# A change to a kernel

A Trainium2 kernel in raw Bass. Each change is traced through the code before it is run; then its result is given, and at the end why.

## The inputs

From the reference program:

~~~python
D_MODEL = 1024
BATCH = 1
SEQ = 1024
DEPTH = 1
N_HEADS = 8
HEAD_DIM = 64
ATT_WIDTH = N_HEADS * HEAD_DIM
PATTERNS = ((128, 1), (512, 4), (2048, 16))
SSM_GROUPS = 16
SSM_GROUP_CH = 16
SSM_WIDTH = SSM_GROUPS * SSM_GROUP_CH
SSM_STATE = 64
D_FF = 2048
CONV_W = 3
IN_WIDTH = 3 * ATT_WIDTH + SSM_WIDTH + 2 * D_MODEL
EPS = 1e-6
NEG_INF = -1e30
CHUNK = 128
A_GROUPS = 8
A_WIDTH = 512
A_HEAD = A_WIDTH // A_GROUPS
B_WIDTH = 512
CONV_WIDTH = 3
C_WIDTH = 512
POOL_WINDOWS = (2, 4, 8, 16)
C_GROUP = C_WIDTH // len(POOL_WINDOWS)
IN_TOTAL = 3 * A_WIDTH + 4 * B_WIDTH + 2 * C_WIDTH + 3 * D_MODEL
RMS_EPS = 1e-6
LN_EPS = 1e-5
_first_inputs = second_inputs
_narrow_inputs = second_inputs
_drawn_inputs = setup_inputs
def setup_inputs(seed=0):
    out = dict(first_inputs(seed))
    for name, value in second_inputs(seed + 1).items():
        if name != "x":
            out[name + "_2"] = value
    return out
def setup_inputs(seed=0):
    import zlib
    import numpy as np
    out = dict(_drawn_inputs(seed))
    spreads = {}
    factors = {'g_mix': 8.0,
     'b_gate': 8.0,
     'a_re': 64.0,
     'a_im': 46.8,
     'log_dt': 55.544,
     'b_re': 64.0,
     'b_im': 57.88,
     'c_re': 64.0,
     'c_im': 58.752,
     'b_glu': 8.0,
     'g_ffn': 5.034,
     'b_conv': 7.328}
    for name, (base, spread) in spreads.items():
        noise = np.random.default_rng([zlib.crc32(name.encode()), seed]).standard_normal(out[name].shape)
        drawn = base * np.exp(spread * noise) if base else spread * noise
        out[name] = __import__('jax').numpy.asarray(drawn.astype(out[name].dtype))
    for name, factor in factors.items():
        out[name] = (out[name] * factor).astype(out[name].dtype)
    return out
~~~

## The kernel

This version passes the check below. Parts that the changes do not touch are left out, as marked.

~~~python
from contextlib import ExitStack, contextmanager
import numpy as np
import concourse.bass as bass
from concourse import mybir
ACT = mybir.ActivationFunctionType
ALU = mybir.AluOpType
F32 = mybir.dt.float32
F32R = mybir.dt.float32r
P = 128
T = 1024
D = 1024
KD = D // P
HALF = 512
NB = 256
HEADS, HD = 8, 64
ATT = HEADS * HD
KA = ATT // P
SSM = 256
# ... lines 19 to 26 stand in the diff
K2 = W2 // P
QB = T // P
WINDOWS = (2, 4, 8, 16)
RMS_EPS, LN_EPS = 1e-6, 1e-5
TWO_PI_PARTS = (6.28125, 4058 / 2**21, 2 * np.pi - 6.28125 - 4058 / 2**21)
ROUND = 1.5 * 2**23
MASKED = -1e30
N_US, N_GATE, N_QKV, N_PROJ, N_OUT, N_FFN = 0, 1, 9, 15, 19, 23
# ... lines 35 to 40 stand in the diff
              conv_b_2=4)
ROWS_B = dict(w_conv=48, g_final=8, norm_g_2=8, conv_w_2=12, pool_scale_2=4)
def places(rows):
    at, out = 0, {}
    for name, n in rows.items():
        out[name] = at
# ... lines 47 to 54 stand in the diff
    def __call__(self, ins):
        ins.then_inc(self.sem, 1)
# ... lines 57 to 59 left out
    def loop(self, trips, per):
        start = self.base + self.n
        with self.eng.Fori(0, trips) as i:
            self.base, self.n = i * per + start, 0
            yield i
            assert self.n == per, (self.n, per)
        self.base, self.n = start + trips * per, 0
def constants():
    p, x = np.arange(P)[:, None], np.arange(T)[None, :]
    delta = p + (T - P) - x
    count = ((delta >= 0) & (delta <= 128)).astype(np.float64)
# ... lines 71 to 87 stand in the diff
    ctx = ExitStack()
    with ctx:
        base = -(-nc.sbuf_base // 32) * 32
        kib = 1024
        def at(name, shape, offset, dt=F32):
            return nc.alloc_sbuf_tensor_at(name, shape, dt, offset=base + offset)
# ... lines 94 to 101 left out
        CONST = 144 * kib
        spot = [CONST]
        def keep(name, shape, dt=F32):
            n = int(np.prod(shape[1:])) * 4
            t = at(name, shape, spot[0], dt)
            spot[0] += -(-n // 32) * 32
            return t
        ident = keep("ident", [P, P])
        ones = keep("ones", [P, P])
        cols_a = keep("cols_a", [P, P])
        cols_b = keep("cols_b", [P, P])
        mod = keep("mod", [P, 48])
        eps_rms = keep("eps_rms", [P, 1])
# ... lines 115 to 131 stand in the diff
        ln_g = keep("ln_g", [P, W2])
        ln_b = keep("ln_b", [P, W2])
        bs_row = keep("bs_row", [P, K2, P])
        w_pool = keep("w_pool", [P, 4, P])
        inv = keep("inv", [P, 4, 16])
        bn = keep("bn", [P, QB, 6])
        bn_mv = keep("bn_mv", [P, QB, 2])
        ln_rstd = keep("ln_rstd", [P, QB])
# ... lines 140 to 146 stand in the diff
        h_t = at("h_t", [P, KD, T], 160 * kib)
        ada_w = at("ada_w", [P, N_ADA_EARLY, KD, NB], 0)
# ... lines 149 to 155 left out
        nrm = at("nrm", [P, 2, T], 104 * kib)
# ... lines 157 to 169 stand in the diff
        k_ll = at("k_ll", [P, 2, T], 16 * kib, F32R)
# ... lines 171 to 173 left out
        bias = at("bias", [P, 2, T], 52 * kib)
# ... lines 175 to 181 left out
        ys_h = at("ys_h", [P, 2, T], 168 * kib, F32R)
        ys_l = at("ys_l", [P, 2, T], 176 * kib, F32R)
# ... lines 184 to 204 left out
        ps = ctx.enter_context(nc.psum_tensor("ps", [P, 4, T], F32))
# ... lines 206 to 215 stand in the diff
            ah_ready a_ready xb_read bc_read bz_read bg_read bp_ready bh_ready b_ready xc_read pooled
            pool_done cz_read cp_ready ch_ready sa_ready pa_read sb_ready pb_read mb_ready sc_ready pc_read
            mc_ready m2_high m2_ready s5_in dt_ready lrdt_ready angle_ready turn_ready mod2_ready passed
# ... lines 219 to 223 left out
        gate_out, gate_back = pair("gate_out"), pair("gate_back")
        h_back, x2_back, row_out = pair("h_back"), pair("x2_back"), pair("row_out")
        ada0_in, x2_out = pair("ada0_in", N_ADA_EARLY // 2), pair("x2_out")
        at_a, n_a = places(ROWS_A)
        at_b, n_b = places(ROWS_B)
        assert n_a == P
        def col_a(name, j=0, n=1):
            return cols_a[:, at_a[name] + j:at_a[name] + j + n]
# ... lines 232 to 236 left out
        def slot(i):
            return ps[:, i, :]
# ... lines 239 to 261 left out
                sp.sem_inc(s["passed"], 1)
# ... lines 263 to 280 left out
                    sp.sem_inc(s["passed"], 1)
# ... lines 282 to 323 left out
                        sp.sem_inc(s["passed"], 1)
# ... lines 325 to 385 left out
            def split(n, k, landed, before=None, kc=KD, landed_ssm=None, place=None):
                src = raw[:, k] if place is None else place
                pool.wait_ge(w_in_[k], landed)
                if landed_ssm:
                    pool.wait_ge(ws_in[k], landed_ssm)
                if before is not None:
                    pool.wait_ge(s["gemm"], before)
                pool.sem_inc(s["passed"], 1)
                for half, done in enumerate((s["w_half"], s["w_split"])):
                    c = slice(half * kc // 2, (half + 1) * kc // 2)
                    nc.gpsimd.tensor_scalar(w_h[:, k, c, :], src[:, c, :], 1.0, None, ALU.mult).then_inc(s["w_high"], 1)
                    pool.wait_ge(s["w_high"], 2 * n + half + 1)
                    nc.gpsimd.tensor_tensor(w_l[:, k, c, :], src[:, c, :],
                                            w_h[:, k, c, :].bitcast(F32), ALU.subtract).then_inc(done, 1)
# ... lines 400 to 411 left out
            stage_step = Steps(pool, s["staged"])
# ... lines 413 to 451 left out
        def _(pe):
# ... lines 453 to 465 left out
            def product_pair(slots, k, kc, high, low, ready, base=0):
                for c in range(kc):
                    pe.wait_ge(ready, base + (c + 1))
                    for cg in range(2):
                        for th in range(2):
                            tok = slice(HALF * th, HALF * th + HALF)
                            for p, (w, x) in enumerate(((w_h, high), (w_h, low), (w_l, high))):
                                last = nc.tensor.matmul(slot(slots[cg])[:, tok], w[:, k, c, P * cg:P * cg + P], x[:, c, tok],
                                                        start=(c == 0 and p == 0), stop=(c == kc - 1 and p == 2),
                                                        skip_group_check=True)
                        if c == kc - 1:
                            last.then_inc(s["gemm"], 1)
            def rows_chunk(dst, k, t0, t, c):
                tok = slice((t0 + t) * P, (t0 + t + 1) * P)
                for p, (w, x) in enumerate(((w_h, act_h), (w_h, act_l), (w_l, act_h))):
                    last = nc.tensor.matmul(dst[:, NB * t:NB * t + NB], x[:, c, tok], w[:, k, c, :],
                                            start=(c == 0 and p == 0), stop=(c == KD - 1 and p == 2),
                                            skip_group_check=True)
                return last
            def product_rows(dst, k, t0):
                for t in range(4):
                    for c in range(KD):
                        last = rows_chunk(dst, k, t0, t, c)
# ... lines 489 to 536 stand in the diff
            nc.tensor.transpose(slot(0)[:, P:P + n_b], rows[0:n_b, 1, :], ident[0:n_b, 0:n_b]).then_inc(s["colt"], 1)
# ... lines 538 to 571 left out
            def ada_columns(i):
# ... lines 573 to 576 left out
                for b in (2 * i, 2 * i + 1):
                    dst = slot(2)[:, 2 * b:2 * b + 2]
# ... lines 579 to 591 left out
            for i in range(SUMMED, N_ADA_EARLY // 2):
# ... lines 593 to 613 stand in the diff
                    split_done(2 * i + N_QKV + b)
                    for cg in range(2):
                        if b:
                            pe.wait_ge(s["qkv_read"], AHEAD + 4 * i + cg + 1)
                        else:
                            pe.wait_ge(s["qkv_read"], AHEAD + 4 * i)
                        product(slot(cg), 1 - b, cg, KD, act_h, act_l).then_inc(s["gemm"], 1)
            for b in range(2):
                split_done(N_QKV + 4 + b)
                for h in range(2):
                    pe.wait_ge(s["qkv_read"], AHEAD + 8 + 2 * b + h - 1)
                    product_rows(slot(h), 1 - b, 4 * h).then_inc(s["gemm"], 1)
            pe.wait_ge(s["yg_ready"], 2)
            for o in range(2):
                for th in range(2):
                    tok = slice(HALF * th, HALF * th + HALF)
# ... lines 630 to 832 left out
            for p in range(2):
# ... lines 834 to 841 left out
                for cg in range(2):
                    c = 2 * p + cg
                    pe.wait_ge(s["pooled"], c + 1)
                    for th in range(2):
                        tok = slice(HALF * th, HALF * th + HALF)
# ... lines 847 to 858 left out
            pe.wait_ge(s["y_ready"], AHEAD + KD)
            for t in range(QB):
                if t >= 4:
                    pe.wait_ge(s["orow"], t - 3)
                for c in range(KD):
                    last = nc.tensor.transpose(slot(t % 4)[:, P * c:P * c + P], y_t[:, c, P * t:P * t + P], ident[:])
                last.then_inc(s["otr2"], 1)
        @block.scalar
# ... lines 867 to 878 stand in the diff
                                  a["log_dt"][0].rearrange("(t g) -> g t", g=2)[g].partition_broadcast(NSTATE))\
                       .then_inc(s["s5_in"], 16)
            act.dma_start(w_glu[:], a["w_glu"][0].rearrange("(k p) n -> p k n", p=P)).then_inc(s["s5_in"], 16)
            act.wait_ge(s["colt_read"], 1)
            A.activation(c_act[:], col_a("c", 0, KD), ACT.Silu).then_inc(s["c_ready"], 1)
# ... lines 884 to 890 stand in the diff
            def squares(k, ready, ahead=0):
                for c in range(KD):
                    if k == 0:
                        act.wait_ge(s["tr"], c + 1)
                        A.activation(h_t[:, c, :], slot(c % 4), ACT.Copy).then_inc(s["h_ready"], 1)
# ... lines 896 to 921 left out
            act.wait_ge(s["h_out"], 16)
# ... lines 923 to 961 stand in the diff
                    act.wait_ge(s["gemm"], 2 * i + units_before(N_QKV) + b + 1)
                    A.activation(qk[:, bass.ds(2 * i + b, 1), :].rearrange("p a n -> p (a n)"), slot(b), ACT.Copy)\
                     .then_inc(s["qkv_read"], 1)
            for b in range(2):
                for h in range(2):
                    act.wait_ge(s["gemm"], units_before(N_QKV + 4 + b) + h + 1)
                    A.activation(v_tok[:, 4 * h:4 * h + 4, NB * b:NB * b + NB],
                                 slot(h).rearrange("p (t n) -> p t n", t=4), ACT.Copy).then_inc(s["qkv_read"], 1)
            act.wait_ge(s["qkv_read"], AHEAD + 12)
# ... lines 971 to 1010 left out
            act.wait_ge(s["staged"], 4 * STAGED - 4)
            act.dma_start(proj_raw[:, 0:KA, :], weights("w_proj_att", slice(0, NB), k=KA)).then_inc(w_in_[1], 16)
            act.dma_start(proj_raw[:, KA:KA + 2, :], weights("w_proj_ssm", slice(0, NB), k=2)).then_inc(ws_in[1], 16)
            heads(HEADS // 2 - 1, True)
# ... lines 1015 to 1021 stand in the diff
                A.activation(in2_h[:, c, :], slot(c), ACT.Copy).then_inc(s["oh_ready"], 1)
            with act.Fori(0, 2) as i:
# ... lines 1024 to 1031 left out
            with act.Fori(0, 4) as q:
                for p in range(2):
                    for cg in range(2):
# ... lines 1035 to 1040 left out
                        A.activation(conv[:, cg, :], slot(cg), ACT.Identity,
                                     scale=cols_b[:, bass.ds(4 * q + (at_b["w_conv"] + c), 1)],
# ... lines 1043 to 1151 left out
        def _(dve):
# ... lines 1153 to 1158 left out
            ldt, dt, lrdt, ang, abr, abi, nr, den_, rcp, fr, fi, t0, t1 = (par[:, i, :] for i in range(13))
# ... lines 1160 to 1170 left out
                step(v.scalar_tensor_tensor(rest, turns, -part, rest, ALU.mult, ALU.add))
            step(v.tensor_scalar(rest, rest, 3.1415925, -3.1415925, ALU.min, ALU.max))
# ... lines 1173 to 1181 stand in the diff
            step(v.tensor_tensor(den_, den_, t0, ALU.add))
            step(v.reciprocal(rcp, den_))
            for dst, x, y, op in ((fr, nr, abi, ALU.add), (fi, abi, nr, ALU.subtract)):
# ... lines 1185 to 1224 left out
            def norm(nu, g, shift, rstd):
# ... lines 1226 to 1230 left out
                for c in range(KD):
                    dve.wait_ge(s["hi_ready"], KD * nu + c + 1)
                    high = act_h[:, c, :].bitcast(F32)
                    if shift is None:
                        ins = v.tensor_tensor(act_l[:, c, :], nrm[:, c % 2, :], high, ALU.subtract)
                    else:
                        ins = v.scalar_tensor_tensor(act_l[:, c, :], nrm[:, c % 2, :], shift(c), high, ALU.add, ALU.subtract)
# ... lines 1238 to 1249 left out
            dve.wait_ge(s["mod_ready"], 1)
# ... lines 1251 to 1328 stand in the diff
                                            log8[:, keys], ALU.mult, ALU.add))
            def smallest(p, t):
                e, qb = tiles[t % NT]
                n = (qb + 1) * P
                dve.wait_ge(s["s_ready"], NT * p + t + 1)
                if t >= 3:
                    if t % 2:
                        dve.wait_ge(s["pt0"], AHEAD + NT * p + t - 3)
                    else:
                        dve.wait_ge(s["pt1"], QB * p + (t - 4) // 2 + 1)
                dve.sem_inc(s["passed"], 1)
# ... lines 1340 to 1387 left out
            for o in range(2):
                dve.wait_ge(s["sig_ready"], 2)
                v.tensor_tensor(yg[:, o, :], yg[:, o, :], gate_st[:, o, :], ALU.mult).then_inc(s["y_gated"], 1)
# ... lines 1391 to 1397 left out
            v.scalar_tensor_tensor(gain[:, 1], mod[:, 4 * KD:5 * KD], 1.0, col_a("g_ffn", 0, KD), ALU.add, ALU.mult)\
# ... lines 1399 to 1405 stand in the diff
            dve.wait_ge(s["ys_ready"], 2)
            with step.loop(2, 4) as i:
                for b in range(2):
                    for cg in range(2):
                        c = 2 * b + cg
                        dve.wait_ge(gate_back[cg], 64 * i + 32 * (b + 1))
                        dve.wait_ge(s["gemm"], 8 * i + units_before(N_PROJ) + 4 * b + 2 * cg + 2)
                        step(v.tensor_tensor(mix[:, 0, :], slot(2 * cg), gate_in[:, cg, 0, :], ALU.mult))
                        v.tensor_tensor(mix[:, 1, :], slot(2 * cg + 1), gate_in[:, cg, 1, :], ALU.mult)\
                         .then_inc(s["proj_read"], 1)
# ... lines 1416 to 1616 left out
                v.tensor_tensor(br[:, cg, :], br[:, cg, :], slot(2 + cg), ALU.mult).then_inc(s["pc_read"], 1)
                dve.wait_ge(s["pc_read"], AHEAD + c + 1)
                v.tensor_tensor(merged[:, c, :], merged[:, c, :], br[:, cg, :], ALU.add).then_inc(s["mc_ready"], 1)
# ... lines 1620 to 1624 left out
                v.tensor_tensor(y_t[:, c, :], y_t[:, c, :], slot(c % 4), ALU.add).then_inc(s["y_ready"], 1)
# ... lines 1626 to 1645 left out
~~~

## The check

Each version is built for the chip and then run in the instruction-level simulator with its race detector on. The run must end, and the outputs must be finite and agree with the reference within bounds. A version can fail by a data race, a semaphore race, a deadlock, NaN or inf, wrong values, a read of memory that it has not written, or a refusal by the build. The simulator fills memory that was never written with NaN and refuses most reads of bytes that still belong to an earlier tile.

## Change 1, to the kernel above

~~~diff
--- before.py
+++ after.py
@@ -19,8 +19,9 @@
 GROUPS, GCH, NSTATE = 16, 16, 64
 STILES = GROUPS * NSTATE // P
 LOGT = 10
-LOGS = 6
-SHORT = 2**LOGS
+CHUNK = 8
+NCH = T // CHUNK
+LOGC = 3
 FF = 2048
 CONV = 3
 W2 = 512
@@ -35,6 +36,9 @@
 N_V2, N_A, N_GA, N_B, N_GB, N_C, N_GC, N_WO, N_END = 55, 57, 61, 69, 77, 85, 89, 97, 101
 N_ADA_EARLY, N_ADA = 8, 24
 SUMMED = 2
+S5_PE = dict(cct_done=1, drive_done=2, taps_done=4, bu_ready=5, local_done=7, y_done=8)
+S5_DVE = dict(zeros_ready=1, krylov_ready=2, ct_ready=4, read_out_ready=5, bu_read=6, x_ready=8, y_read=9)
+S5_ACT = dict(drive_ready=1, taps_ready=3, yc_ready=4)
 def units_before(n):
     return 2 * n if n <= N_PROJ else 30 + 4 * (n - N_PROJ) if n <= N_OUT else 2 * n + 8
 ROWS_A = dict(b_ada=48, g_mix=8, b_gate=16, g_ffn=8, b_conv=16, c=8, a_re=8, a_im=8, d_skip=2, b_glu=2,
@@ -47,8 +51,8 @@
         at += n
     return out, at
 AHEAD = 1
-RAISED = """gate_read bu_read qkv_read o_ready proj_read out_read down_read y_ready pv f_ready pa_read
-    pb_read pc_read mb_ready mc_ready bct_done y_done sa_ready sb_ready sc_ready pt0 sm_ready""".split()
+RAISED = """gate_read qkv_read o_ready proj_read out_read down_read y_ready pv f_ready pa_read
+    pb_read pc_read mb_ready mc_ready sa_ready sb_ready sc_ready pt0 sm_ready""".split()
 class Steps:
     def __init__(self, eng, sem):
         self.eng, self.sem, self.base, self.n = eng, sem, 0, 0
@@ -71,17 +75,11 @@
     count += (delta >= 0) & (delta <= 512) & (delta % 4 == 0)
     count += (delta >= 0) & (delta <= 2048) & (delta % 16 == 0)
     log8 = np.where(count > 0, 8 * np.log(np.maximum(count, 1)), MASKED)
-    ch, st = np.arange(P)[None, None, :], np.arange(P)[:, None, None]
-    k = np.arange(4)[None, :, None]
-    mask_b = (ch // GCH == 2 * k + st // NSTATE)
-    mask_c = mask_b.transpose(2, 1, 0)
     inv = np.stack([1.0 / np.minimum(np.arange(1, 17), w) for w in WINDOWS])
     return dict(
         k_ident=np.eye(P, dtype=np.float32),
         k_delta=np.ascontiguousarray(delta, np.float32),
         k_log8=np.ascontiguousarray(log8, np.float32),
-        k_mask_b=np.ascontiguousarray(mask_b, np.float32),
-        k_mask_c=np.ascontiguousarray(mask_c, np.float32),
         k_inv=np.ascontiguousarray(np.broadcast_to(inv[None], (P, 4, 16)), np.float32),
     )
 def build(nc, a, out):
@@ -115,17 +113,15 @@
         gain = keep("gain", [P, 2, KD])
         c_act = keep("c_act", [P, KD])
         late = spot[0]
-        mask_b = keep("mask_b", [P, 4, P])
-        mask_c = keep("mask_c", [P, 4, P])
         bb = keep("bb", [P, 2, STILES, GCH])
-        cc = keep("cc", [P, 2, 2, NSTATE])
-        mag = keep("mag", [P, STILES])
+        cc = keep("cc", [P, 2, 2, 2, NSTATE])
+        ct = keep("ct", [P, 3, STILES, GCH])
+        mag = keep("mag", [P, STILES, LOGC + 1])
         turn = keep("turn", [P, 2, STILES, LOGT])
-        cur = keep("cur", [P, 2, 4, LOGT])
-        cmag = keep("cmag", [P, 4])
-        bct_place = spot[0]
-        bct = keep("bct", [P, 2, 4, P])
+        step_turn = keep("step_turn", [P, 2, STILES, LOGC + 1])
+        power = keep("power", [P, 2, STILES, CHUNK + 1])
         w_glu = keep("w_glu", [P, 2, SSM])
+        prep = keep("prep", [P, 4, STILES, LOGT])
         assert spot[0] <= 160 * kib, spot[0] / kib
         spot[0] = late
         wst = keep("wst", [P, 8, P])
@@ -140,7 +136,6 @@
         assert spot[0] <= 160 * kib, spot[0] / kib
         x_tok = at("x_tok", [P, QB, D], 96 * kib)
         rows = at("rows", [P, 2, P], 200 * kib)
-        prep = at("prep", [P, 4, STILES, LOGT], bct_place)
         b_in = at("b_in", [P, 2, STILES, GCH], 201 * kib)
         prep2 = at("prep2", [P, STILES, GCH], 202 * kib + 512)
         par = at("par", [P, 13, STILES], 202 * kib)
@@ -157,13 +152,21 @@
         rstd2 = at("rstd2", [P, 2, T], 112 * kib)
         qk = at("qk", [P, 2 * KA, T], 96 * kib)
         s5 = at("s5", [P, 8, T], 96 * kib)
-        turns0 = at("turns0", [P, 2, STILES, SHORT], 203 * kib)
-        part0 = at("part0", [P, 2, 2, STILES, SHORT // 2], 96 * kib)
+        spin = at("spin", [P, 2, STILES, NCH], 96 * kib)
+        part0 = at("part0", [P, 2, 2, STILES, NCH // 2], 104 * kib)
+        u_c = at("u_c", [P, GROUPS, NCH], 120 * kib)
+        krylov = at("krylov", [P, 2, STILES, CHUNK, GCH], 168 * kib)
+        drive = at("drive", [P, STILES, 2, P], 176 * kib)
+        read_out = at("read_out", [P, 2, STILES, CHUNK, GCH], 168 * kib)
+        y_c = at("y_c", [P, GROUPS, NCH], 176 * kib)
+        toep = at("toep", [P, GROUPS, P], 160 * kib)
+        taps_s = at("taps_s", [P, GROUPS, GCH], 200 * kib)
+        zeros = at("zeros", [P, 2, (CHUNK - 1) * GCH], 201 * kib)
+        decay = at("decay", [P, STILES, NCH], 203 * kib)
         yg = at("yg", [P, 2, T], 160 * kib)
         v_tok = at("v_tok", [P, QB, ATT], 168 * kib)
         us = at("us", [P, 2, T], 184 * kib)
         gate_st = at("gate_st", [P, 2, T], 192 * kib)
-        bc = at("bc", [P, 4, P], 200 * kib)
         o_tok = at("o_tok", [P, QB, ATT], 184 * kib)
         q2 = at("q2", [P, 2, T], 0, F32R)
         k_hh = at("k_hh", [P, 2, T], 8 * kib, F32R)
@@ -206,10 +209,12 @@
         gates_d = nc.dram_tensor("gates_scratch", [2 * KD, P, T], F32).ap()
         h_d = nc.dram_tensor("h_scratch", [KD, P, T], F32).ap()
         x2_d = nc.dram_tensor("x2_scratch", [KD, P, T], F32).ap()
+        us_d = nc.dram_tensor("us_scratch", [2, P, T], F32).ap()
+        ys_d = nc.dram_tensor("ys_scratch", [2, P, T], F32).ap()
+        taps_d = nc.dram_tensor("taps_scratch", [GROUPS, GCH, 2 * CHUNK - 1, GCH], F32).ap()
         names = """vec_in const_in x_in late_in attn_in g_row_in dve act colt colt_read c_ready consts_ready tr
             h_ready h_out ada_done mod_ready mod_read sq_ready sq_used std_ready rstd_ready t_ready hi_ready
-            u_ready w_high w_half w_split gemm us_ready gate_read bc_ready bct_done bct_copied bu_ready bu_read
-            x_ready y_done y_read yg_ready qkv_read glu_done sig_ready ys_ready staged s_ready sm_ready
+            u_ready w_high w_half w_split gemm us_ready gate_read s5_pe s5_dve s5_act s5_store u_in s5_load yg_ready qkv_read glu_done sig_ready ys_ready staged s_ready sm_ready
             p_ready pt0 pt1 ptc0 ptc1 pv o_ready otr oh_ready ot_ready ysh proj_read mix_ready mh_ready
             merged_ready out_read acc_ready silu_ready a_read v_read fh_ready f_ready down_read x2_ready
             sums_ready ada_summed gate_half ada_row row_copied ptshort k0_ready ms2_ready diag_ready rstd2_ready wst_done wst_ready wst_masked v2_read vn_ready au_read sg_done sg_read az_read ap_ready
@@ -489,48 +494,65 @@
                 return last
             def split_done(n):
                 pe.wait_ge(s["w_split"], n + 1)
-            def gate_unit(ch, t, cg):
+            def gate_unit(j):
+                t, cg = j // 2, j % 2
                 if cg == 0:
-                    split_done(4 * ch + N_GATE + t)
-                j = 2 * t + cg
+                    split_done(N_GATE + t)
                 for th in range(2):
-                    if j:
-                        pe.wait_ge(s["gate_read"], AHEAD + 16 * ch + 2 * j + th - 1)
-                    else:
-                        pe.wait_ge(s["gate_read"], AHEAD + 16 * ch)
+                    pe.wait_ge(s["gate_read"], AHEAD + (2 * j + th - 1 if j else 0))
                     product_half(slot(0), (N_GATE + t) % 2, cg, KD, act_h, act_l, th)\
                         .then_inc(s["gemm"] if th else s["gate_half"], 1)
-            def s5_matrices(ch, t):
-                pe.wait_ge(s["bc_ready"], 4 * ch + t + 1)
-                if t:
-                    pe.wait_ge(s["bu_read"], AHEAD + 8 * ch + 2 * t - 1)
-                else:
-                    pe.wait_ge(s["bu_read"], AHEAD + 8 * ch)
-                for m in range(4):
-                    last = nc.tensor.transpose(slot(1)[:, P * m:P * m + P], bc[:, m, :], ident[:])
-                last.then_inc(s["bct_done"], 1)
-            def s5_in(ch, t):
-                pe.wait_ge(s["bct_copied"], 4 * ch + t + 1)
-                if t:
-                    pe.wait_ge(s["bu_read"], AHEAD + 8 * ch + 2 * t)
+            def group_rows(g):
+                return slice(NSTATE * (g % 2), NSTATE * (g % 2) + NSTATE)
+            def s5_columns():
                 for m in range(2):
-                    for th in range(2):
-                        tok = HALF * th
-                        last = nc.tensor.matmul(slot(1 + m)[:, tok:tok + HALF], bct[:, t % 2, m, :],
-                                                us[:, bass.ds(ch, 1), tok:tok + HALF].rearrange("p a n -> p (a n)"),
-                                                start=True, stop=True)
-                    last.then_inc(s["bu_ready"], 1)
-            def s5_out(ch, t):
-                pe.wait_ge(s["x_ready"], 4 * ch + t + 1)
-                if t == 0:
-                    pe.wait_ge(s["y_read"], ch)
-                for th in range(2):
-                    tok = slice(HALF * th, HALF * th + HALF)
+                    for h in range(2):
+                        last = nc.tensor.transpose(slot(3)[:, P * (2 * m + h):P * (2 * m + h) + P],
+                                                   cc[:, m, h].rearrange("p a n -> p (a n)"), ident[:])
+                last.then_inc(s["s5_pe"], 1)
+            def s5_matrices():
+                pe.wait_ge(s["s5_dve"], S5_DVE["krylov_ready"] + 1)
+                for j in range(STILES):
                     for m in range(2):
-                        last = nc.tensor.matmul(slot(3)[:, tok], bct[:, t % 2, 2 + m, :], s5[:, 6 + m, tok],
-                                                start=(t == 0 and m == 0), stop=(t == 3 and m == 1),
-                                                skip_group_check=True)
-                last.then_inc(s["y_done"], 1)
+                        last = nc.tensor.transpose(slot(1 + j // 4)[:, P * (2 * (j % 4) + m):P * (2 * (j % 4) + m) + P],
+                                                   krylov[:, m, j].rearrange("p t c -> p (t c)"), ident[:])
+                    if j % 4 == 3:
+                        last.then_inc(s["s5_pe"], 1)
+                pe.wait_ge(s["s5_dve"], S5_DVE["ct_ready"])
+                for g in range(GROUPS):
+                    for m in range(2):
+                        last = nc.tensor.matmul(slot(3)[:, HALF * (g % 2) + GCH * (g // 2):HALF * (g % 2) + GCH * (g // 2 + 1)],
+                                                krylov[group_rows(g), m, g // 2].rearrange("p t c -> p (t c)"),
+                                                ct[group_rows(g), 2 * m, g // 2, :], start=(m == 0), stop=(m == 1))
+                last.then_inc(s["s5_pe"], 1)
+            def s5_in():
+                pe.wait_ge(s["s5_act"], S5_ACT["drive_ready"] + 1)
+                pe.wait_ge(s["u_in"], 16 * CHUNK)
+                for m in range(2):
+                    for g in range(GROUPS):
+                        j = g // 2
+                        last = nc.tensor.matmul(slot(1 + m)[group_rows(g), NCH * j:NCH * j + NCH],
+                                                drive[:, j, m, group_rows(g)], u_c[:, g, :], start=True, stop=True)
+                    last.then_inc(s["s5_pe"], 1)
+            def s5_local():
+                pe.wait_ge(s["s5_load"], 16 * CHUNK)
+                pe.wait_ge(s["s5_dve"], S5_DVE["bu_read"] + 1)
+                for g in range(GROUPS):
+                    last = nc.tensor.matmul(slot(1 + g % 2)[:, NCH * (g // 2):NCH * (g // 2) + NCH], toep[:, g, :], u_c[:, g, :],
+                                            start=(g // 2 % 4 == 0), stop=False, skip_group_check=True)
+                last.then_inc(s["s5_pe"], 1)
+            def s5_out():
+                pe.wait_ge(s["s5_dve"], S5_DVE["read_out_ready"])
+                pe.wait_ge(s["s5_dve"], S5_DVE["x_ready"])
+                for g in range(GROUPS):
+                    j = g // 2
+                    for m in range(2):
+                        last = nc.tensor.matmul(slot(1 + g % 2)[:, NCH * j:NCH * j + NCH],
+                                                read_out[group_rows(g), m, j].rearrange("p t c -> p (t c)"),
+                                                s5[group_rows(g), 6 + m, NCH * j:NCH * j + NCH],
+                                                start=False, stop=(m == 1), skip_group_check=True)
+                    if g >= GROUPS - 2:
+                        last.then_inc(s["s5_pe"], 1)
             pe.wait_ge(s["vec_in"], 16 * (len(ROWS_A) + len(ROWS_B)))
             pe.wait_ge(s["const_in"], 16)
             nc.tensor.transpose(slot(0)[:, 0:P], rows[:, 0, :], ident[:])
@@ -593,21 +615,15 @@
                 ada_columns(i)
             split_done(0)
             product_pair((0, 1), 0, KD, act_h, act_l, s["u_ready"])
+            pe.wait_ge(s["s5_in"], 16 * 9)
+            s5_columns()
             pe.wait_ge(s["us_ready"], 2)
             pe.wait_ge(s["mod_read"], 1)
-            with pe.Fori(0, 2) as ch:
-                s5_matrices(ch, 0)
-                s5_in(ch, 0)
-                for t in range(4):
-                    gate_unit(ch, t, 0)
-                    if t:
-                        s5_out(ch, t - 1)
-                    if t < 3:
-                        s5_matrices(ch, t + 1)
-                    gate_unit(ch, t, 1)
-                    if t < 3:
-                        s5_in(ch, t + 1)
-                s5_out(ch, 3)
+            between = {3: s5_matrices, 5: s5_in, 7: s5_local, 9: s5_out}
+            for j in range(2 * KD):
+                gate_unit(j)
+                if j in between:
+                    between[j]()
             pe.wait_ge(s["gate_read"], AHEAD + 4 * KD)
             with pe.Fori(0, 2) as i:
                 for b in range(2):
@@ -867,12 +883,12 @@
         def _(act):
             A = nc.scalar
             step = Steps(act, s["act"])
-            act.dma_start(mask_b[:], a["k_mask_b"]).then_inc(s["s5_in"], 16)
-            act.dma_start(mask_c[:], a["k_mask_c"]).then_inc(s["s5_in"], 16)
             for m, name in enumerate(("b_re", "b_im")):
                 act.dma_start(b_in[:, m], a[name][0].rearrange("(t g) n c -> (g n) t c", g=2)).then_inc(s["s5_in"], 16)
             for m, name in enumerate(("c_re", "c_im")):
-                act.dma_start(cc[:, m], a[name][0].rearrange("(h g) c n -> (g c) h n", h=2)).then_inc(s["s5_in"], 16)
+                for copy in range(2):
+                    act.dma_start(cc[:, m, :, copy, :], a[name][0].rearrange("(h g) c n -> (g c) h n", h=2))\
+                       .then_inc(s["s5_in"], 16)
             with nc.allow_non_contiguous_dma(reason="sixteen time steps, one value for each state"):
                 for g in range(2):
                     act.dma_start(par[NSTATE * g:NSTATE * g + NSTATE, 0, :],
@@ -884,7 +900,8 @@
             act.wait_ge(s["s5_in"], 16 * 9)
             A.activation(par[:, 1, :], par[:, 0, :], ACT.Exp).then_inc(s["dt_ready"], 1)
             act.wait_ge(s["lrdt_ready"], 1)
-            step(A.activation(mag[:], par[:, 2, :], ACT.Exp))
+            for i in range(LOGC + 1):
+                step(A.activation(mag[:, :, i], par[:, 2, :], ACT.Exp, scale=float(2**i)))
             act.wait_ge(s["angle_ready"], 1)
             step(A.activation(turn[:, 0], prep[:, 3, :, :], ACT.Sin))
             A.activation(turn[:, 1], prep[:, 2, :, :], ACT.Sin).then_inc(s["turn_ready"], 1)
@@ -923,39 +940,75 @@
             act.wait_ge(s["u_ready"], KD)
             for cg in range(2):
                 act.wait_ge(s["gemm"], cg + 1)
-                A.activation(us[:, cg, :], slot(cg), ACT.Copy).then_inc(s["us_ready"], 1)
-            def gate(ch, j):
+                A.activation(us[:, cg, :].rearrange("p (t k) -> p k t", t=CHUNK),
+                             slot(cg).rearrange("p (k t) -> p k t", t=CHUNK), ACT.Copy).then_inc(s["us_ready"], 1)
+            for cg in range(2):
+                act.wait_ge(s["us_ready"], cg + 1)
+                act.dma_start(us_d[cg], us[:, cg, :]).then_inc(s["s5_store"], 16)
+            def gate(j):
                 k = j % 2
                 if j >= 2:
-                    act.wait_ge(gate_out[k], AHEAD + 64 * ch + 16 * (j // 2))
-                else:
-                    act.wait_ge(gate_out[k], AHEAD + 64 * ch)
+                    act.wait_ge(gate_out[k], AHEAD + 16 * (j // 2))
                 for th in range(2):
                     tok = slice(HALF * th, HALF * th + HALF)
                     if th:
-                        act.wait_ge(s["gemm"], 8 * ch + units_before(N_GATE) + j + 1)
+                        act.wait_ge(s["gemm"], units_before(N_GATE) + j + 1)
                     else:
-                        act.wait_ge(s["gate_half"], 8 * ch + j + 1)
-                    act.sem_inc(s["passed"], 1)
+                        act.wait_ge(s["gate_half"], j + 1)
                     A.activation(gate_st[:, k, tok], slot(0)[:, tok], ACT.Sigmoid,
-                                 bias=cols_a[:, bass.ds(8 * ch + (at_a["b_gate"] + j), 1)]).then_inc(s["gate_read"], 1)
-                act.wait_ge(s["gate_read"], AHEAD + 16 * ch + 2 * j + 2)
-                act.dma_start(gates_d[bass.ds(8 * ch + j, 1)].rearrange("a p t -> p (a t)"), gate_st[:, k, :])\
-                   .then_inc(gate_out[k], 16)
-            def matrices(ch, t):
-                act.wait_ge(s["bct_done"], AHEAD + 4 * ch + t + 1)
-                A.activation(bct[:, t % 2].rearrange("p m n -> p (m n)"), slot(1)[:, 0:4 * P], ACT.Copy)\
-                 .then_inc(s["bct_copied"], 1)
-            with act.Fori(0, 2) as ch:
-                matrices(ch, 0)
-                for t in range(4):
-                    gate(ch, 2 * t)
-                    if t < 3:
-                        matrices(ch, t + 1)
-                    gate(ch, 2 * t + 1)
-                act.wait_ge(s["y_read"], ch + 1)
-                y = yg[:, bass.ds(ch, 1), :].rearrange("p a n -> p (a n)")
-                A.activation(y, y, ACT.Gelu_apprx_tanh).then_inc(s["yg_ready"], 1)
+                                 bias=col_a("b_gate", j)).then_inc(s["gate_read"], 1)
+                act.wait_ge(s["gate_read"], AHEAD + 2 * j + 2)
+                act.dma_start(gates_d[j], gate_st[:, k, :]).then_inc(gate_out[k], 16)
+            def chunks_back():
+                act.wait_ge(s["s5_store"], 32)
+                for i in range(CHUNK):
+                    act.dma_start(u_c[GCH * i:GCH * i + GCH, :, :],
+                                  us_d.rearrange("h (g c) (t k) -> t c (h g) k", c=GCH, t=CHUNK)[CHUNK - 1 - i])\
+                       .then_inc(s["u_in"], 16)
+            def matrices():
+                for i in range(2):
+                    act.wait_ge(s["s5_pe"], S5_PE["drive_done"] + i)
+                    A.activation(drive[:, 4 * i:4 * i + 4].rearrange("p j m n -> p (j m n)"), slot(1 + i), ACT.Copy)\
+                     .then_inc(s["s5_act"], 1)
+                act.wait_ge(s["s5_pe"], S5_PE["taps_done"])
+                A.activation(taps_s[:].rearrange("p (j g) c -> p g j c", g=2),
+                             slot(3).rearrange("p (g j c) -> p g j c", g=2, c=GCH)[:, :, 0:STILES, :], ACT.Copy)\
+                 .then_inc(s["s5_act"], 1)
+                act.wait_ge(s["s5_dve"], S5_DVE["zeros_ready"])
+                act.dma_start(taps_d[:, :, 0:CHUNK - 1, :].rearrange("(a g) c q e -> (g c) a (q e)", a=2), zeros[:])\
+                   .then_inc(s["s5_store"], 16)
+                act.wait_ge(s["s5_act"], S5_ACT["taps_ready"])
+                for i in range(CHUNK):
+                    act.dma_start(taps_d.rearrange("g c q e -> q c g e")[CHUNK - 1 + i],
+                                  taps_s[GCH * i:GCH * i + GCH, :, :]).then_inc(s["s5_store"], 16)
+            def toeplitz():
+                act.wait_ge(s["s5_store"], 16 * (3 + CHUNK))
+                for i in range(CHUNK):
+                    act.dma_start(toep[GCH * i:GCH * i + GCH, :, :],
+                                  taps_d.rearrange("g c q e -> c g (q e)")[:, :, GCH * i:GCH * i + P])\
+                       .then_inc(s["s5_load"], 16)
+            def chunks_out():
+                for i in range(2):
+                    act.wait_ge(s["s5_pe"], S5_PE["y_done"] + i)
+                    A.activation(y_c[:].rearrange("p (j g) k -> p g j k", g=2)[:, i],
+                                 slot(1 + i).rearrange("p (j k) -> p j k", j=STILES), ACT.Copy)\
+                     .then_inc(s["s5_act"], 1)
+                act.wait_ge(s["s5_act"], S5_ACT["yc_ready"] + 1)
+                for i in range(CHUNK):
+                    act.dma_start(ys_d.rearrange("h (g c) (t k) -> t c (h g) k", c=GCH, t=CHUNK)[i],
+                                  y_c[GCH * i:GCH * i + GCH, :, :]).then_inc(s["s5_store"], 16)
+            def outputs_back():
+                act.wait_ge(s["s5_store"], 16 * (3 + 2 * CHUNK))
+                for h in range(2):
+                    act.dma_start(yg[:, h, :], ys_d[h]).then_inc(s["s5_load"], 16)
+            behind = {1: chunks_back, 4: matrices, 5: toeplitz, 10: chunks_out, 12: outputs_back}
+            for j in range(2 * KD):
+                gate(j)
+                if j in behind:
+                    behind[j]()
+            for ch in range(2):
+                act.wait_ge(s["s5_dve"], S5_DVE["y_read"] + ch)
+                A.activation(yg[:, ch, :], yg[:, ch, :], ACT.Gelu_apprx_tanh).then_inc(s["yg_ready"], 1)
             act.wait_ge(s["yg_ready"], 2)
             with act.Fori(0, 4) as i:
                 for b in range(2):
@@ -1015,7 +1068,8 @@
             act.wait_ge(s["staged"], HEADS * STAGED - 4)
             for o in range(2):
                 act.wait_ge(s["y_gated"], o + 1)
-                A.activation(ys_h[:, o, :], yg[:, o, :], ACT.Copy).then_inc(s["ysh"], 1)
+                A.activation(ys_h[:, o, :].rearrange("p (k t) -> p k t", t=CHUNK),
+                             yg[:, o, :].rearrange("p (t k) -> p k t", t=CHUNK), ACT.Copy).then_inc(s["ysh"], 1)
             act.wait_ge(s["w_split"], N_PROJ + 1)
             for c in range(KA):
                 act.wait_ge(s["otr"], c + 1)
@@ -1173,9 +1227,9 @@
             step(v.scalar_tensor_tensor(comp, rest, -1.0, rest, ALU.mult, ALU.min))
             v.tensor_scalar(comp, comp, np.pi / 2, None, ALU.add).then_inc(s["angle_ready"], 1)
             dve.wait_ge(s["turn_ready"], 1)
-            cos1, sin1 = turn[:, 0, :, 0], turn[:, 1, :, 0]
-            step(v.tensor_tensor(abr, mag[:], cos1, ALU.mult))
-            step(v.tensor_tensor(abi, mag[:], sin1, ALU.mult))
+            for m, ab in enumerate((abr, abi)):
+                step(v.tensor_tensor(step_turn[:, m], turn[:, m, :, 0:LOGC + 1], mag[:], ALU.mult))
+                step(v.tensor_copy(ab, step_turn[:, m, :, 0]))
             step(v.tensor_scalar(nr, abr, 1.0, None, ALU.subtract))
             step(v.tensor_tensor(den_, a_re, a_re, ALU.mult))
             step(v.tensor_tensor(t0, a_im, a_im, ALU.mult))
@@ -1251,78 +1305,80 @@
             norm(0, gain[:, 0], lambda c: mod[:, c:c + 1], slot(3))
             dve.wait_ge(s["h_out"], 16)
             dve.wait_ge(s["u_ready"], KD)
-            step(v.memset(turns0[:, 0, :, 0:1], 1.0))
-            step(v.memset(turns0[:, 1, :, 0:1], 0.0))
-            for j in range(LOGS):
-                n = 2**j
+            v.memset(zeros[:], 0.0).then_inc(s["s5_dve"], 1)
+            def doubled(table, n, by):
                 for m in range(2):
-                    by = turn[:, m, :, j].unsqueeze(1).unsqueeze(3).to_broadcast([P, 2, STILES, n])
-                    step(v.tensor_tensor(part0[:, m, :, :, 0:n], turns0[:, :, :, 0:n], by, ALU.mult))
+                    f = by(m).unsqueeze(1).unsqueeze(3).to_broadcast([P, 2, STILES, n])
+                    step(v.tensor_tensor(part0[:, m, :, :, 0:n], table[:, :, :, 0:n], f, ALU.mult))
                 for m, op in enumerate((ALU.subtract, ALU.add)):
-                    step(v.tensor_tensor(turns0[:, m, :, n:2 * n], part0[:, 0, m, :, 0:n], part0[:, 1, 1 - m, :, 0:n], op))
+                    step(v.tensor_tensor(table[:, m, :, n:2 * n], part0[:, 0, m, :, 0:n], part0[:, 1, 1 - m, :, 0:n], op))
+            for table in (power, spin):
+                step(v.memset(table[:, 0, :, 0:1], 1.0))
+                step(v.memset(table[:, 1, :, 0:1], 0.0))
+            for i in range(LOGC):
+                doubled(power, 2**i, lambda m, i=i: step_turn[:, m, :, i])
+            step(v.tensor_copy(power[:, :, :, CHUNK], step_turn[:, :, :, LOGC]))
             cs, sn, wa, wb, wd, we, xre, xim = (s5[:, i, :] for i in range(8))
-            def matrices(ch, t):
-                if t:
-                    dve.wait_ge(s["bct_done"], AHEAD + 4 * ch + t)
+            def by_state(x):
+                return x.rearrange("p (j k) -> p j k", j=STILES)
+            def steps_of(m, k0):
+                return power[:, m, :, k0:k0 + CHUNK].unsqueeze(3).to_broadcast([P, STILES, CHUNK, GCH])
+            def over_steps(x):
+                return x.unsqueeze(2).to_broadcast([P, STILES, CHUNK, GCH])
+            tmp = wd.rearrange("p (j t c) -> p j t c", j=STILES, t=CHUNK)
+            for m, (x, y, op) in enumerate(((0, 1, ALU.subtract), (1, 0, ALU.add))):
+                step(v.tensor_tensor(krylov[:, m], steps_of(0, 0), over_steps(bb[:, x]), ALU.mult))
+                step(v.tensor_tensor(tmp, steps_of(1, 0), over_steps(bb[:, y]), ALU.mult))
+                v.tensor_tensor(krylov[:, m], krylov[:, m], tmp, op).then_inc(s["s5_dve"], 1)
+                dve.wait_ge(s["s5_dve"], S5_DVE["krylov_ready"] + m)
+            dve.wait_ge(s["s5_pe"], S5_PE["cct_done"])
+            for g in range(2):
+                own = slice(NSTATE * g, NSTATE * g + NSTATE)
+                step(v.tensor_copy(ct[own, 0:2].rearrange("p m j c -> p (m j) c"),
+                                   slot(3)[own, 0:4 * P].rearrange("p (j g c) -> p j g c", g=2, c=GCH)[:, :, g, :]))
+            v.tensor_scalar(ct[:, 2], ct[:, 1], -1.0, None, ALU.mult).then_inc(s["s5_dve"], 1)
+            for i in range(LOGC, LOGT):
+                doubled(spin, 2**(i - LOGC), lambda m, i=i: turn[:, m, :, i])
+            step(v.tensor_copy(decay[:], mag[:, :, LOGC:LOGC + 1].to_broadcast([P, STILES, NCH])))
+            step(v.memset(decay[:, :, 0:1], 0.0))
+            dve.wait_ge(s["s5_pe"], S5_PE["drive_done"] + 1)
+            dve.wait_ge(s["s5_pe"], S5_PE["taps_done"])
+            dve.wait_ge(s["s5_dve"], S5_DVE["ct_ready"])
+            step(v.tensor_tensor(read_out[:, 0], steps_of(0, 1), over_steps(ct[:, 0]), ALU.mult))
+            step(v.tensor_tensor(tmp, steps_of(1, 1), over_steps(ct[:, 1]), ALU.mult))
+            step(v.tensor_tensor(read_out[:, 0], read_out[:, 0], tmp, ALU.subtract))
+            step(v.tensor_tensor(read_out[:, 1], steps_of(1, 1), over_steps(ct[:, 0]), ALU.mult))
+            step(v.tensor_tensor(tmp, steps_of(0, 1), over_steps(ct[:, 1]), ALU.mult))
+            v.scalar_tensor_tensor(read_out[:, 1], read_out[:, 1], -1.0, tmp, ALU.mult, ALU.subtract)\
+             .then_inc(s["s5_dve"], 1)
+            dve.wait_ge(s["s5_pe"], S5_PE["bu_ready"])
+            step(v.tensor_tensor(wa, cs, slot(1), ALU.mult))
+            v.tensor_tensor(wb, sn, slot(1), ALU.mult).then_inc(s["s5_dve"], 1)
+            dve.wait_ge(s["s5_pe"], S5_PE["bu_ready"] + 1)
+            dve.wait_ge(s["s5_dve"], S5_DVE["read_out_ready"])
+            step(v.tensor_tensor(wd, sn, slot(2), ALU.mult))
+            v.tensor_tensor(we, cs, slot(2), ALU.mult).then_inc(s["s5_dve"], 1)
+            dve.wait_ge(s["s5_dve"], S5_DVE["bu_read"] + 1)
+            step(v.tensor_tensor(wa, wa, wd, ALU.add))
+            step(v.tensor_tensor(we, we, wb, ALU.subtract))
+            held = decay[:].rearrange("p j k -> p (j k)")
+            step(v.tensor_tensor_scan(wd, held, wa, 0.0, ALU.mult, ALU.add))
+            step(v.tensor_tensor_scan(wb, held, we, 0.0, ALU.mult, ALU.add))
+            dve.wait_ge(s["s5_pe"], S5_PE["local_done"])
+            for x in (xre, xim):
+                step(v.memset(by_state(x)[:, :, 0:1], 0.0))
+            for x, (p, q, op) in ((xre, (cs, sn, ALU.subtract)), (xim, (sn, cs, ALU.add))):
+                step(v.tensor_tensor(wa, p, wd, ALU.mult))
+                step(v.tensor_tensor(we, q, wb, ALU.mult))
+                ins = v.tensor_tensor(by_state(x)[:, :, 1:NCH], by_state(wa)[:, :, 0:NCH - 1], by_state(we)[:, :, 0:NCH - 1], op)
+                if x is xre:
+                    step(ins)
                 else:
-                    dve.wait_ge(s["bct_done"], AHEAD + 4 * ch)
-                for m in range(2):
-                    rep = bb[:, m, bass.ds(4 * ch + t, 1), :].to_broadcast([P, P // GCH, GCH])
-                    step(v.tensor_tensor(bc[:, m, :].rearrange("p (a c) -> p a c", c=GCH),
-                                         mask_b[:, t, :].rearrange("p (a c) -> p a c", c=GCH), rep, ALU.mult))
-                rep = cc[:, 0, bass.ds(ch, 1), :].to_broadcast([P, 2, NSTATE])
-                step(v.tensor_tensor(bc[:, 2, :].rearrange("p (a n) -> p a n", a=2),
-                                     mask_c[:, t, :].rearrange("p (a n) -> p a n", a=2), rep, ALU.mult))
-                rep = cc[:, 1, bass.ds(ch, 1), :].to_broadcast([P, 2, NSTATE])
-                v.scalar_tensor_tensor(bc[:, 3, :].rearrange("p (a n) -> p a n", a=2), rep, -1.0,
-                                       mask_c[:, t, :].rearrange("p (a n) -> p a n", a=2), ALU.mult, ALU.mult)\
-                 .then_inc(s["bc_ready"], 1)
-            with step.loop(2, 227 - 16 * LOGS) as ch:
-                for m in range(2):
-                    step(v.tensor_copy(cur[:, m], turn[:, m, bass.ds(4 * ch, 4), :]))
-                step(v.tensor_copy(cmag[:], mag[:, bass.ds(4 * ch, 4)]))
-                matrices(ch, 0)
-                for t in range(4):
-                    for m, table in enumerate((cs, sn)):
-                        step(v.tensor_copy(table[:, 0:SHORT],
-                                           turns0[:, m, bass.ds(4 * ch + t, 1), :].rearrange("p a n -> p (a n)")))
-                    for j in range(LOGS, LOGT):
-                        n = 2**j
-                        c1, s1 = cur[:, 0, t, j:j + 1], cur[:, 1, t, j:j + 1]
-                        step(v.tensor_scalar(wa[:, 0:n], sn[:, 0:n], s1, None, ALU.mult))
-                        step(v.tensor_scalar(wb[:, 0:n], cs[:, 0:n], s1, None, ALU.mult))
-                        step(v.scalar_tensor_tensor(cs[:, n:2 * n], cs[:, 0:n], c1, wa[:, 0:n], ALU.mult, ALU.subtract))
-                        step(v.scalar_tensor_tensor(sn[:, n:2 * n], sn[:, 0:n], c1, wb[:, 0:n], ALU.mult, ALU.add))
-                    if t < 3:
-                        matrices(ch, t + 1)
-                    dve.wait_ge(s["bu_ready"], 8 * ch + 2 * t + 1)
-                    step(v.tensor_tensor(wa, cs, slot(1), ALU.mult))
-                    v.tensor_tensor(wb, sn, slot(1), ALU.mult).then_inc(s["bu_read"], 1)
-                    dve.wait_ge(s["bu_ready"], 8 * ch + 2 * t + 2)
-                    step(v.tensor_tensor(wd, sn, slot(2), ALU.mult))
-                    v.tensor_tensor(we, cs, slot(2), ALU.mult).then_inc(s["bu_read"], 1)
-                    dve.wait_ge(s["bu_read"], AHEAD + 8 * ch + 2 * t + 2)
-                    step(v.tensor_tensor(wa, wa, wd, ALU.add))
-                    step(v.tensor_tensor(we, we, wb, ALU.subtract))
-                    decay = cmag[:, t:t + 1].to_broadcast([P, T])
-                    step(v.tensor_tensor_scan(wd, decay, wa, 0.0, ALU.mult, ALU.add))
-                    step(v.tensor_tensor_scan(wb, decay, we, 0.0, ALU.mult, ALU.add))
-                    step(v.tensor_tensor(wa, cs, wd, ALU.mult))
-                    step(v.tensor_tensor(we, sn, wb, ALU.mult))
-                    if t:
-                        dve.wait_ge(s["y_done"], AHEAD + 4 * ch + t)
-                    else:
-                        dve.wait_ge(s["y_done"], AHEAD + 4 * ch)
-                    step(v.tensor_tensor(xre, wa, we, ALU.subtract))
-                    step(v.tensor_tensor(wa, sn, wd, ALU.mult))
-                    step(v.tensor_tensor(we, cs, wb, ALU.mult))
-                    v.tensor_tensor(xim, wa, we, ALU.add).then_inc(s["x_ready"], 1)
-                    dve.wait_ge(s["x_ready"], 4 * ch + t + 1)
-                dve.wait_ge(s["y_done"], AHEAD + 4 * ch + 4)
-                one = us[:, bass.ds(ch, 1), :].rearrange("p a n -> p (a n)")
-                dst = yg[:, bass.ds(ch, 1), :].rearrange("p a n -> p (a n)")
-                v.scalar_tensor_tensor(dst, one, cols_a[:, bass.ds(ch + at_a["d_skip"], 1)], slot(3), ALU.mult, ALU.add)\
-                 .then_inc(s["y_read"], 1)
+                    ins.then_inc(s["s5_dve"], 1)
+            for ch in range(2):
+                dve.wait_ge(s["s5_load"], 16 * (CHUNK + 2))
+                v.scalar_tensor_tensor(yg[:, ch, :], us[:, ch, :], col_a("d_skip", ch), yg[:, ch, :], ALU.mult, ALU.add)\
+                 .then_inc(s["s5_dve"], 1)
             dve.wait_ge(s["qkv_read"], AHEAD + 12)
             def head_bias(p, e, keys=slice(0, T)):
                 step(v.scalar_tensor_tensor(bias[:, e % 2, keys], delta[:, keys], slopes[:, bass.ds(2 * p + e, 1)],
@@ -1399,7 +1455,10 @@
              .then_inc(s["mod_ready"], 1)
             for o in range(2):
                 dve.wait_ge(s["ysh"], o + 1)
-                v.tensor_tensor(ys_l[:, o, :], yg[:, o, :], ys_h[:, o, :].bitcast(F32), ALU.subtract).then_inc(s["ys_ready"], 1)
+                v.tensor_tensor(ys_l[:, o, :].rearrange("p (k t) -> p k t", t=CHUNK),
+                                yg[:, o, :].rearrange("p (t k) -> p k t", t=CHUNK),
+                                ys_h[:, o, :].bitcast(F32).rearrange("p (k t) -> p k t", t=CHUNK), ALU.subtract)\
+                 .then_inc(s["ys_ready"], 1)
             for c in range(KA):
                 dve.wait_ge(s["oh_ready"], c + 1)
                 v.tensor_tensor(in2_l[:, c, :], slot(c), in2_h[:, c, :].bitcast(F32), ALU.subtract).then_inc(s["ot_ready"], 1)
~~~

### Trace

1. Hunks in order.
- Constants: CHUNK=8, NCH=128, LOGC=3, and the S5_PE, S5_DVE, S5_ACT tables.
- RAISED loses bu_read, bct_done, y_done. The masks go.
- CONST area: cc doubled; ct, step_turn and power are new, and prep gets its own space.
- Overlays: spin, part0, u_c, krylov, drive, read_out, y_c, toep, taps_s, zeros, decay.
- DRAM scratch us_d, ys_d, taps_d; six semaphores replace eight.
- PE: gate units unrolled, with five S5 routines in slots 1, 2, 3.
- ACT: c loaded twice, four mag columns, us stored as (t k), DMA shuffles, gates unrolled.
- DVE: chunked scan. ys_h and ys_l go back to (k t).

2. CONST space. Before late: 4·512+192+32+64+32 = 2368 bytes. Then bb 1024, cc 2048, ct 1536, mag 128, turn 640, step_turn 256, power 576, w_glu 2048, prep 1280 make 9536. The total 11904 is below 16384. w_glu now sits at late+6208, so it meets ln_b and bs_row instead of w_pool. The waits on those later loads are left out.

3. Do the overlays collide? In KiB: spin 96–104 is exactly cs and sn; part0 104–112 is wa and wb; tmp is wd at 112; u_c 120–128 is xre and xim. krylov and read_out hold 168–176, drive and y_c 176–184, toep 160–168 (also yg), taps_s 200–201, zeros 201 plus 896 bytes, decay 203–207. us (184–192) and gate_st (192–200) are clear of them. DVE waits `h_out` 16 and `u_ready` KD before writing over h_t; ACT waits both too before u_c and toep are loaded. No printed earlier owner remains live.

4. Semaphore numbers. DVE: zeros 1, krylov 2 and 3, ct 4, read_out 5, wb 6, we 7, xim 8, yg 9 and 10. PE: columns 1, drive 2 and 3, taps 4, bu 5 and 6, local 7, y 8 and 9. ACT: drive 1 and 2, taps 3, y_c 4 and 5. All match the tables. s5_in: b 2, c 4, log_dt 2, w_glu 1 is 9, still `16 * 9`.

5. Can a DMA wait be met by the wrong increments? The Trainium skill's DMA page warns that DMAs sharing a semaphore can fill a partial count. s5_store: two stores, wait 32; one zeros and eight taps, wait 176; eight outputs, wait 304. Each wait covers everything issued so far, and ACT issues the next set after it. s5_load: eight loads, PE waits 128; the two yg loads follow y_done, which follows that PE wait. u_in is 8·16. The suspicion fails.

6. Deadlock by hand. PE does gates 0–3, then s5_matrices, needing krylov and ct; ct needs cct_done, issued before the gates. ACT runs chunks_back after gate 1 and matrices after gate 4; PE's gate 4 follows s5_matrices, which never waits on ACT's later work. PE s5_in follows gate 5 and needs ACT matrices after gate 4. toeplitz follows ACT gate 5; s5_local follows PE gate 7. s5_out follows PE gate 9 and needs x_ready, which needs local_done 7. ACT chunks_out follows gate 10. Every dependency points backward.

7. Columns. cc block (m,h) transposes to rows (copy,n), columns (gl,c). The DVE copy splits 512 columns as (j=16, g=2, c=16); j = 8m+4h+gl//2, so ct[rows of g, m, group//2] is right. Slot 3 was norm's rstd, freed by u_ready KD inside product_pair.

8. Taps. `HALF * (g % 2)` puts even groups (row tile 0) and odd groups (row tile 64) in different banks, which matters because different row tiles of one tiling mode may not write one bank and quadrant together. m=0 uses Cr and m=1 uses −Ci; the sum is Re(C·K). PE waits `ct_ready`, so DVE has read slot 3. ACT reads columns 0–127 of each half, all written.

9. Toeplitz indices. taps_d[q=7+i] is lag i, and q 0–6 are zeros. toep row block i, output t reads q=i+t, lag i+t−7. u_c block i holds time 7−i, so the lag agrees. The last slice is 112:240 of 240 and stays in bounds. Drive pairs A^t B with u[7−t], the state at chunk end.

10. Does accumulation survive? s5_local starts at j=0 and j=4, the first write into each bank; j=1–3 and 5–7 find bits clear and overwrite. s5_out uses start=False on the same columns, whose bits are set, so it adds. Even groups go to slot 1 and odd to slot 2, so row tiles again never share a bank. Gates between write only slot 0. PE waited bu_read+1 = 7 first.

11. Bank conflicts. drive copy 0 reads slot 1 while PE writes slot 2. DVE at bu_ready reads slot 1 while m=1 writes slot 2. y_done at g=14 is slot 1's last write; g=15 is slot 2. QKV's first write to slot 1 waits `gate_read` AHEAD+32; ACT waits yc_ready+1 before gates 11–15, so its reads are over.

12. Arithmetic. power n=1,2,4 fills 0–7 and step_turn index 3 gives A^8. spin uses turns 3–9, n=1 to 64, filling 128; part0's last dimension is 64, enough. decay is |A|^8 with zero at each k=0, separating the eight tiles in the flat scan. wa=cs·dr+sn·di and we=cs·di−sn·dr undo the rotation. x is shifted one chunk with column 0 zero. read_out uses powers 1–8, with −Pi·Cr−Pr·Ci as the imaginary part. This equals the old recurrence.

13. Overwrites. read_out over krylov waits PE 3 and 4. xre and xim over u_c wait local_done. y_c over drive waits y_done. yg over toep is loaded after y_done. tmp, wa and we are guarded by step, or by s5_dve waits where then_inc replaces step. qk and v_tok over these come after yg_ready.

14. Orders and shapes. ACT stores us as (t k); us_d, ys_d and yg keep that order; d_skip, GLU and gating are pointwise over tokens or matmuls within one order. ys_h and ys_l both convert back. (h g) merges, since 8·16384 = 131072. Vector operands have at most three free dimensions, start on equal partitions and use at most one PSUM input. DMA last dimensions are contiguous, 16 or more floats.

15. Removed waits. gate_out waits for j<2 held only AHEAD, and gate_st had no earlier DMA of this loop. mag's four columns each pass through step before turn_ready, which DVE waits for. abr and abi are copied from step_turn after its step.

16. No fault was found. The riskiest access is u_c under xre and xim, closed by `dve.wait_ge(s["s5_pe"], S5_PE["local_done"])`. The residual doubt is the late loads over the moved w_glu, whose waits are unseen. The forecast is a pass.

Verdict before the run: it passes the check (chance of passing: 83 in 100).

### Result

The version read memory that it had not written, or went out of bounds.

~~~text
RuntimeError: Attempt to read data for sbuf tensor s5_100 (id: 58) accessed memory that's potentially conflicting with
  - spin_101 (line 91, 
~~~

## Trying a fix

The message says that a read through `s5` touched bytes that belong to `spin`; it is cut after "line 91," so the reading instruction is not named, and 91 is listed for `spin_101`. `spin` is [P, 2, STILES, NCH] at 96 KiB, 2·8·128·4 = 8192 bytes. `s5` also starts at 96 KiB, and its rows 0 and 1, `cs` and `sn`, are those same 8192 bytes. `doubled(spin, ...)` writes the table under the name `spin`, and `step(v.tensor_tensor(wa, cs, slot(1), ALU.mult))` then reads it under the name `s5`. No write through `s5` to those bytes comes between. The line that allocates `spin` set this off. The old code copied `turns0` into `cs` and `sn`. The repair can write and read the table through one tensor; a view of `s5` does so with one line. `part0` and `u_c` are rewritten through `s5` before `wa`, `wb`, `xre` and `xim` are read.

~~~diff
--- before.py
+++ after.py
@@ -153,5 +153,5 @@
         qk = at("qk", [P, 2 * KA, T], 96 * kib)
         s5 = at("s5", [P, 8, T], 96 * kib)
-        spin = at("spin", [P, 2, STILES, NCH], 96 * kib)
+        spin = s5[:, 0:2, :].rearrange("p m (j k) -> p m j k", k=NCH)
         part0 = at("part0", [P, 2, 2, STILES, NCH // 2], 104 * kib)
         u_c = at("u_c", [P, GROUPS, NCH], 120 * kib)
~~~

The table now occupies the same addresses in the same order, but its writes and the reads by `cs` and `sn` both belong to `s5`, so the refusal goes. No semaphore count or space total changes, and slices of the view keep their strides. The scan, the read-out and the DRAM shuffles had likely not finished before the stop, so a later fault may show. The moved `w_glu` under late loads with unseen waits is the main doubt. Chance of passing: 69 in 100.

The patched version passed the check.

The run confirms that the name mismatch between `spin` and `s5` was what the check refused, and that no later fault stops this version there. The patch only quiets the check: addresses, instructions and waits are as before. The forecast's doubt about `w_glu` rested on left-out lines; the run bore out no fault there. Nothing was run on a chip.

## Why change 1 failed

The deciding rule comes from the check's own text and the message: the simulator refuses most reads through one tensor while the bytes belong to another, even where address and layout agree. Before the change, `step(v.tensor_copy(table[:, 0:SHORT], ...))` and the doubling steps wrote `cs` and `sn` through `s5` itself, so their reads met the rule.

By the code a chip would not be harmed by this: tile j, chunk k lands at element 128·j+k under either name, and the `step` calls order writes before reads on DVE. That is not run on a chip.

The trace in hindsight. Step 3 went wrong. It wrote "spin 96–104 is exactly cs and sn" and then closed with "No printed earlier owner remains live." The first sentence is true of the addresses; the second does not settle the read. The step asked only whether two live values collide, and assumed that equal addresses suffice for a handover. It never asked under which tensor the bytes of `cs` were written, although the stated check refuses most reads of bytes that belong to an earlier tile. Step 12 followed the values through `spin` into the rotation by `cs` and `sn` without noticing the change of name.

Step 16 wrongly found no fault and forecast a pass. It ranked `u_c` under `xre` and `xim` as riskiest; that is an overwrite, closed by `local_done`. Its other doubt, the late loads over the moved `w_glu`, showed no fault in the run of the patched version. Step 2's total of 11904 bytes recounts correctly.

To carry over. When a change lays a new SBUF tensor over an existing one, check for every read that its bytes were last written through the same allocation; matching address and layout do not satisfy this simulator.
